# A change to a kernel

A Trainium2 kernel in raw Bass. Each change is traced through the code before it is run; then its result is given, and at the end why.

## The inputs

From the reference program:

~~~python
D_MODEL = 1024
BATCH = 1
SEQ = 512
DEPTH = 2
GRID_W = 64
CTX_LEN = 256
HEAD_DIM = 64
N_MIXERS = 4
GROUP_HEADS = D_MODEL // (N_MIXERS * HEAD_DIM)
GROUP_WIDTH = GROUP_HEADS * HEAD_DIM
KV_HEADS = GROUP_HEADS // 2
KV_WIDTH = KV_HEADS * HEAD_DIM
Q_BLOCK = 128
WINDOW = 128
ROPE_THETA = 10000.0
GLA_DK = HEAD_DIM // 2
GLA_KW = GROUP_HEADS * GLA_DK
GLA_GATE_RANK = 16
GLA_GATE_TAU = 16.0
GLA_CHUNK = 64
MLSTM_CHUNK = 64
D_FF = 4 * D_MODEL
N_MOD = 6
EPS = 1e-6
NEG = -1e30
IN_SPLITS = (GROUP_WIDTH, KV_WIDTH, KV_WIDTH,
             GROUP_WIDTH, KV_WIDTH, KV_WIDTH,
             GLA_KW, GLA_KW, GROUP_WIDTH, GROUP_WIDTH, 2 * GLA_GATE_RANK,
             GROUP_WIDTH, GROUP_WIDTH, GROUP_WIDTH, GROUP_WIDTH,
             2 * GROUP_HEADS, 2 * GROUP_HEADS)
IN_WIDTH = sum(IN_SPLITS)
kernel_name = 'hybrid_parallel_heads_dit_block'
_drawn_inputs = setup_inputs
def setup_inputs(seed: int = 0) -> dict:
    key = jax.random.key(seed)
    ks = jax.random.split(key, 24)
    f32 = jnp.float32
    nrm = lambda k, shape, s: jax.random.normal(k, shape, f32) * s
    D = D_MODEL
    return {
        'x': nrm(ks[0], (BATCH, SEQ, D), 1.0),
        'c': nrm(ks[1], (BATCH, D), 1.0),
        'ctx': nrm(ks[2], (BATCH, CTX_LEN, D), 1.0),
        'c_ctx': nrm(ks[3], (D,), 1.0),
        'w_mod': nrm(ks[4], (DEPTH, D, N_MOD * D), 0.5 * D ** -0.5),
        'b_mod': nrm(ks[5], (DEPTH, N_MOD * D), 0.02),
        'g_norm1': 1.0 + nrm(ks[6], (DEPTH, D), 0.02),
        'g_norm2': 1.0 + nrm(ks[7], (DEPTH, D), 0.02),
        'w_in': nrm(ks[8], (DEPTH, D, IN_WIDTH), D ** -0.5),
        'g_q_a': 1.0 + nrm(ks[9], (DEPTH, HEAD_DIM), 0.02),
        'g_k_a': 1.0 + nrm(ks[10], (DEPTH, HEAD_DIM), 0.02),
        'g_q_b': 1.0 + nrm(ks[11], (DEPTH, HEAD_DIM), 0.02),
        'g_k_b': 1.0 + nrm(ks[12], (DEPTH, HEAD_DIM), 0.02),
        'sink_b': nrm(ks[13], (DEPTH, GROUP_HEADS), 0.5),
        'w_gla_gate': nrm(ks[14], (DEPTH, 2, GLA_GATE_RANK, GLA_KW), GLA_GATE_RANK ** -0.5),
        'b_gla_gate': nrm(ks[15], (DEPTH, 2, GLA_KW), 0.1),
        'g_gla_out': 1.0 + nrm(ks[16], (DEPTH, HEAD_DIM), 0.02),
        'b_mlstm_i': nrm(ks[17], (DEPTH, 2, GROUP_HEADS), 0.1),
        'b_mlstm_f': 3.0 + nrm(ks[18], (DEPTH, 2, GROUP_HEADS), 0.5),
        'g_mlstm_out': 1.0 + nrm(ks[19], (DEPTH, HEAD_DIM), 0.02),
        'w_out': nrm(ks[20], (DEPTH, D, D), D ** -0.5),
        'w_mlp1': nrm(ks[21], (DEPTH, D, D_FF), D ** -0.5),
        'w_mlp2': nrm(ks[22], (DEPTH, D_FF, D), D_FF ** -0.5),
    }
def setup_inputs(seed=0):
    import zlib
    import numpy as np
    out = dict(_drawn_inputs(seed))
    spreads = {}
    factors = {'g_norm1': 6.718,
     'g_norm2': 4.381,
     'g_q_a': 8.0,
     'g_k_a': 8.0,
     'g_q_b': 8.0,
     'g_k_b': 8.0,
     'sink_b': 8.0,
     'b_gla_gate': 8.0,
     'g_gla_out': 8.0,
     'b_mlstm_i': 64.0,
     'g_mlstm_out': 64.0}
    for name, (base, spread) in spreads.items():
        noise = np.random.default_rng([zlib.crc32(name.encode()), seed]).standard_normal(out[name].shape)
        drawn = base * np.exp(spread * noise) if base else spread * noise
        out[name] = __import__('jax').numpy.asarray(drawn.astype(out[name].dtype))
    for name, factor in factors.items():
        out[name] = (out[name] * factor).astype(out[name].dtype)
    return out
~~~

## The kernel

This version passes the check below. Parts that the changes do not touch are left out, as marked.

~~~python
import numpy as np
import concourse.bass as bass
from concourse import mybir
F32 = mybir.dt.float32
F32R = mybir.dt.float32r
BF16 = mybir.dt.bfloat16
U8 = mybir.dt.uint8
ALU = mybir.AluOpType
ACT = mybir.ActivationFunctionType
AX_X = mybir.AxisListType.X
P = 128
D_MODEL = 1024
# ... lines 13 to 18 left out
KD = D_MODEL // P
TILES = T // P
# ... lines 21 to 28 left out
WC = 256
MOD_SLOTS = N_MOD * D_MODEL // WC
IN_SLOTS = 12
OUT_SLOTS = D_MODEL // WC
QUARTERS = 4
BLOCKS = 4
PROJ = IN_SLOTS + OUT_SLOTS
LAYER_SLOTS = PROJ + QUARTERS * 2 * BLOCKS
PHASES = 14
FIRST_MODS = 8
# ... lines 39 to 92 left out
        self.term = None
    def add(self, k=1):
        self.n += k
        return self.at(0)
    def at(self, back):
        v = self.n + back
        return v if self.term is None else self.term + v
# ... lines 100 to 106 left out
        self.term = None
def build(nc, x_in, ctx_in, w_big, w_mod, vecs, consts, gla_gate, rows, out):
    def place(name, off, shape, dt=F32):
        return nc.alloc_sbuf_tensor_at(name, [P] + list(shape), dt, offset=off)
# ... lines 111 to 119 left out
    raw = [keep(f"raw{r}", [KD, WC]) for r in range(2)]
    w_hi = [keep(f"w_hi{r}", [KD, WC], F32R) for r in range(2)]
    w_lo_at = cur[0]
    w_lo = [keep(f"w_lo{r}", [KD, WC], F32R) for r in range(2)]
    w_sum = [place(f"w_sum{r}", w_lo_at + r * KD * WC * 4, [KD, WC]) for r in range(2)]
# ... lines 125 to 164 left out
    TB = T * 4
    RH = cur[0]
    RS = RH + KD * TB
    RU = RS + KD * TB
    RV = RU + 16 * TB
# ... lines 170 to 175 left out
    SLOT = KD * WC * 4
    xin = [place(f"xin{j}", RU + j * D_MODEL * 4, [D_MODEL]) for j in range(TILES)]
# ... lines 178 to 183 stand in the diff
    sqx = [place(f"sqx{j}", RV + j * D_MODEL * 4, [KD, P]) for j in range(2)]
    xout = place("xout", RH, [LAT_TILES, D_MODEL])
    tmp = [place(f"tmp{i}", RV + i * TB, [T]) for i in range(8)]
    ft = [None] * FEATS
    v_ab = place("v_ab", RU + 6 * TB, [TILES, 256])
    for i in range(6):
        ft[i] = place(f"ft{i}", RU + i * TB, [T])
    for i in range(6, FEATS):
        ft[i] = place(f"ft{i}", RU + (i + 2) * TB, [T])
    SPARE = RU + 15 * TB
# ... lines 194 to 197 left out
    yT_hi = place("yT_hi", RU, [KD, T], F32R)
    yT_lo = place("yT_lo", RU + KD * TB, [KD, T], F32R)
    hid_hi = place("hid_hi", RU, [KD, T], F32R)
    hid_lo = place("hid_lo", RU + KD * TB, [KD, T], F32R)
    h_mlp = place("h_mlp", RH, [KD, T])
    hid = place("hid", RU, [KD, T])
# ... lines 204 to 214 left out
    raw21 = place("raw21", RS + SLOT, [KD, WC])
    raw22 = place("raw22", RS + 2 * SLOT, [KD, WC])
# ... lines 217 to 256 left out
    ps = nc.alloc_psum_tensor("ps", [P, 4096], F32)
# ... lines 258 to 263 left out
    def bank(b, a=0, n=512):
        return ps[:, b * 512 + a:b * 512 + a + n]
# ... lines 266 to 269 left out
    S = {}
    def sem(name):
        if name not in S:
            S[name] = nc.alloc_semaphore(name)
        return S[name]
    def tile_landed(name):
        return sem(f"tile_landed{('11', '12', '21', '22').index(name)}")
# ... lines 277 to 290 left out
    def chunk(t, c_):
        return wide(t)[:, :, 256 * c_:256 * c_ + 256]
# ... lines 293 to 363 left out
        at = level_half(bb[d], l, li, d)[:, :, h - 1 if d == 0 else 0]
        return bc(at, h)
    blk = nc.Block()
    with blk:
        @blk.sync
        def _(sp):
# ... lines 370 to 372 left out
            for j in range(TILES):
                src = x_in[cols(j), :] if j < LAT_TILES else ctx_in[cols(j - LAT_TILES), :]
                sp.dma_start(xin[j][:], src).then_inc(sem(f"tile_landed{j}"), 16)
            mods = Tally()
            los, sums, wts = Tally(), Tally(), Tally()
            def load_mod(idx, to=raw[1]):
                if mods.term is not None or mods.n > 0:
                    sp.wait_ge(sem("mod_summed"), mods.at(0))
                sp.dma_start(to[:], idx).then_inc(sem("mod_landed"), 16)
                mods.add()
            def load_w(idx, w):
                if w == PROJ:
                    sp.wait_ge(sem("mw_lo"), 2 * PHASES * (QUARTERS - 1) + 24)
                elif w == MLP_1 + 1:
                    sp.wait_ge(sem("row_done"), ROWS)
                elif w > MLP_1:
                    sp.wait_ge(sem("lo_ready"), wts.at(-1))
                elif w > 0:
                    sp.wait_ge(sem("lo_ready"), w)
                sp.dma_start(raw[raw_of(w)][:], idx).then_inc(landed(w)[0], 16)
# ... lines 393 to 398 left out
            def load_block(name, i, part):
                b = ("11", "12", "21", "22").index(name)
                n = PROJ + part * BLOCKS + b
# ... lines 402 to 406 left out
                sp.dma_start(mlp_raw[name][:], src).then_inc(tile_landed(name), 16)
            def wslot(n):
                return w_big[n].rearrange("p (k m) -> p k m", k=KD)
            def mslot(n):
                return w_mod[n].rearrange("p (k m) -> p k m", k=KD)
            load_w(wslot(0), 0)
# ... lines 413 to 426 stand in the diff
                w0, d0 = l * PROJ, l * LAYER_SLOTS
                for s in range(IN_SLOTS):
                    for m in range(2):
                        if in_mod(l, s + 1, m) is not None:
                            load_mod(mslot(in_mod(l, s + 1, m)))
# ... lines 432 to 441 left out
                if l == 0:
                    load_mod(mslot(out_mod(l, 0)))
# ... lines 444 to 462 left out
                sp.wait_ge(sem("big_done"), slot_done(w0 + IN_SLOTS))
# ... lines 464 to 467 left out
                sp.wait_ge(sem("lo_ready"), PROJ)
# ... lines 469 to 479 left out
                def mlp_loads(i, off, first, last):
# ... lines 481 to 493 left out
                    def op_load(P_, ahead=0):
                        sp.wait_ge(sem("big_done"), bigs.at(2 * op_user_before(P_) + 2 + 2 * PHASES * ahead))
# ... lines 496 to 516 left out
                    sp.wait_ge(sem("mw_sum"), sums.at(4))
# ... lines 518 to 537 left out
                    if not last:
                        sp.wait_ge(sem("mw_sum"), sums.at(8 + 4))
                        block("21", 1, 0)
                        sp.wait_ge(sem("mw_lo"), los.at(PHASES + 10))
                        block("11", 1, 0)
                        sp.wait_ge(sem("mw_lo"), los.at(PHASES + 12))
                        block("12", 1, 0)
                        op_load(0, 1)
                        sp.wait_ge(sem("mw_lo"), los.at(PHASES + 14))
                        block("22", 1, 0)
                        op_load(1, 1)
                        sp.wait_ge(sem("mod_summed"), mods.at(0))
# ... lines 550 to 567 left out
                sp.wait_ge(sem("mw_lo"), 2 * PHASES * (QUARTERS - 1) + 26)
# ... lines 569 to 578 left out
        def _(gp):
            def low(n, r, raw_r=0):
                gp.wait_ge(sem("hi_ready"), n)
                for x in range(LOW_PARTS):
                    ks = slice(x * KD // LOW_PARTS, (x + 1) * KD // LOW_PARTS)
                    ins = nc.gpsimd.tensor_tensor(w_lo[r][:, ks, :], raw[raw_r][:, ks, :],
                                                  w_hi[r][:, ks, :].bitcast(F32), ALU.subtract)
                ins.then_inc(sem("lo_ready"), 1)
# ... lines 587 to 593 left out
            def gla_step(l, q):
                n = n_q(l)
                def exponents(li):
                    ek = eqk[li % 2][:, 1, :]
                    tt = nc.gpsimd.tensor_tensor
                    tt(level_half(ek, l, li, 0), level_ref(l, li, 0), level_half(bb[0], l, li, 0), ALU.subtract)
                    tt(level_half(ek, l, li, 1), level_ref(l, li, 1), level_half(bb[1], l, li, 1),
                       ALU.subtract).then_inc(sem("ek_raw"), 1)
                def decayed_k(li):
                    gp.wait_ge(sem("ek_ready"), 7 * l + li)
                    ek = eqk[li % 2][:, 1, 0:n]
                    nc.gpsimd.tensor_tensor(ek, ft[7][:, 0:n], ek, ALU.mult).then_inc(sem("kl_ready"), 1)
                x = q - LEVELS_AT
                if q == 16:
                    gp.wait_ge(sem("decay_sums"), 2 * TILES * (l + 1))
                    exponents(1)
                elif 0 <= x < 14 and x % 2 == 0:
                    decayed_k(x // 2 + 1)
                elif 0 <= x < 12:
                    li = (x - 1) // 2 + 2
                    if li >= 3:
# ... lines 615 to 622 stand in the diff
                gp.wait_ge(sem("yc_ready"), TILES * l + nj)
                gp.wait_ge(sem("oc_done"), TILES * l + nj)
                nc.gpsimd.tensor_tensor(sq_c[:, 0:nj, :], yc, yc, ALU.mult).then_inc(sem("sqc_ready"), 1)
                gp.wait_ge(sem("gate_ready"), 2 * l + 1)
                gp.wait_ge(sem("sqc_ready"), 2 * l + 1)
                nc.gpsimd.tensor_tensor(yc, yc, ro[:, 0:nj, 0:256], ALU.mult).then_inc(sem("sqc_ready"), 1)
                gp.wait_ge(sem("sqc_ready"), 2 * (l + 1))
                gp.wait_ge(sem("rstdc_ready"), l + 1)
                yc = yc.rearrange("p j (h c) -> p (j h) c", c=64)
                nc.gpsimd.tensor_tensor(yc, yc, bc(ms_c[:, 0:nj * 4], 64), ALU.mult).then_inc(sem("c_ready"), 1)
            def low_ab(l):
                n = n_q(l)
                for k in range(4):
                    gp.wait_ge(sem("y_hi"), 8 * l + k + 1)
                    nc.gpsimd.tensor_tensor(yT_lo[:, k, 0:n], yT_ab[:, k, 0:n], yT_hi[:, k, 0:n].bitcast(F32),
                                            ALU.subtract).then_inc(sem("yab_lo"), 1)
            for l in range(DEPTH):
                if l == 1:
                    low(l * PROJ + 1, 0)
                    gp.wait_ge(sem("h_ready"), KD + 6)
                low(l * PROJ + 2, 1)
# ... lines 644 to 650 stand in the diff
            low(MLP_1 + 2, 1, raw_of(MLP_1 + 1))
            lows(MLP_1 + 2, N_W)
        @blk.scalar
        def _(act):
            big = Tally()
# ... lines 656 to 659 left out
            def split_hi(w, i=None):
                if w >= N_W:
                    return
                land, n = landed(w)
                if i is not None:
                    act.wait_ge(land, i * 64 + n)
                    act.wait_ge(sem("big_done"), i * 16 + slot_done(w - 2))
                else:
                    act.wait_ge(land, n)
                    if PROJ <= w < PROJ + 2:
                        act.wait_ge(sem("big_done"), slot_done(PROJ - 1) + 2 * PHASES * QUARTERS - 2 * (PROJ + 1 - w))
                    elif w >= 2:
                        act.wait_ge(sem("big_done"), slot_done(w - 2))
                nc.scalar.activation(w_hi[w % 2][:], raw[raw_of(w)][:], ACT.Copy).then_inc(sem("hi_ready"), 1)
# ... lines 674 to 687 left out
            for j in range(TILES):
                act.wait_ge(sem("x_trans"), j + 1)
# ... lines 690 to 706 left out
            def norm_mlp(l, n_t):
# ... lines 708 to 728 left out
                for k in range(KD + 1):
# ... lines 730 to 733 left out
                    if k == 4:
                        high_w(1, 0)
# ... lines 736 to 741 stand in the diff
                hn = T_("h")
                t_n, hh_n = T_("t"), T_("h_hi")
                if l == 1 and which == 1:
                    split_hi(PROJ + 1)
# ... lines 746 to 748 left out
                if split is not None:
# ... lines 750 to 773 left out
            def gla_step(l, q):
# ... lines 775 to 891 left out
                            act.wait_ge(sem("big_done"), big.at(0))
# ... lines 893 to 907 left out
                act.wait_ge(sem("big_done"), big.at(0))
# ... lines 909 to 975 left out
            def finish(l):
                n = n_q(l)
                nj = n // P
                def high(k, src, ready):
                    act.wait_ge(*ready)
# ... lines 981 to 990 left out
            def plain_quarter(n_t, w0, i, last):
# ... lines 992 to 995 left out
                for s in range(QW1 + QW2):
                    for m in range(2):
                        g = 2 * s + m
                        big.add()
                        if s < QW1:
                            act.wait_ge(sem("big_done"), big.at(0))
# ... lines 1002 to 1013 left out
            def high_w(P_, c_):
                p, r, part = P_ % 7, P_ % 2, P_ // 7
                if p in (0, 1, 6):
                    name = {0: "11", 1: "12", 6: "22"}[p]
                    act.wait_ge(tile_landed(name), landed_n.at(16 * (part + 1)))
                    src = chunk(mlp_raw[name], c_)
                else:
                    act.wait_ge(sem("mw_sum"), sums.at(8 * part + {2: (3, 4), 3: (5, 7), 4: (1, 2), 5: (6, 8)}[p][c_]))
                    src = chunk(w_sum[r], c_) if p in (2, 3) else chunk(mlp_raw[{4: "11", 5: "12"}[p]], c_)
                act.wait_ge(sem("big_done"), big.at(2 * (P_ - 2) + c_ + 1))
                nc.scalar.activation(chunk(w_hi[r], c_), src, ACT.Copy).then_inc(sem("mw_hi"), 1)
            def mlp_quarter(l, n_t, first, last, norm_next=False):
                h = n_t // 2
                def high_a(P_):
                    p, part = P_ % 7, P_ // 7
                    u = op_user_before(P_)
                    act.wait_ge(sem("big_done"), big.at(2 * u + 2))
# ... lines 1031 to 1034 left out
                    if p in (2, 4, 6):
                        act.wait_ge(sem("t_sum"), tsum.at(t0 + {2: 1, 4: 3, 6: 4}[p]))
                        src = op_t[buf(P_)][:, :, 0:h]
                    elif p == 3:
                        act.wait_ge(sem("t_sum"), tsum.at(t0 + 2))
# ... lines 1040 to 1047 left out
                def past_sums(P_, c_):
                    nh, th = {0: (0, 0), 1: (0, 0), 2: (1, 1), 3: (0, 1), 4: (1, 1), 5: (0, 1), 6: (1, 0)}.get(P_, (0, 0))
                    at = hid[:, 4 * nh + 2 * c_:4 * nh + 2 * c_ + 2, th * h:(th + 1) * h]
                    if P_ in (0, 2, 3):
                        act.wait_ge(sem("big_done"), big.at(2 * P_ + c_ + 1))
                        nc.scalar.activation(at, banks_of(P_, c_, h), ACT.Copy).then_inc(sem("kept"), 1)
                    elif P_ in (1, 4, 5, 6):
                        if P_ == 6:
                            act.wait_ge(sem("big_done"), big.at(2 * P_ + c_ + 1))
# ... lines 1057 to 1061 left out
                def square_x(P_, c_):
# ... lines 1063 to 1066 left out
                    if sq[th]:
                        act.wait_ge(sem("t_sum"), tsum.at(3))
                    if sq[th] and added:
                        act.wait_ge(sem("acc_added"), T_("acc").n + max(1, added - 1))
                    nc.scalar.activation(to, xT[:, 4 * nh + 2 * c_:4 * nh + 2 * c_ + 2, th * h:(th + 1) * h],
# ... lines 1072 to 1078 stand in the diff
                    if norm_next and P_ != 9 and done in LAST_OF_X:
                        square_x(done, 0)
                        square_x(done, 1)
                    if 6 <= P_ < 13:
# ... lines 1083 to 1089 stand in the diff
                    split_hi(PROJ)
                    square_x(13, 0)
                    rstd(slice(HALF, T), bank(5, 0, HALF))
# ... lines 1093 to 1096 left out
            for l in range(DEPTH):
                n_t = T if l == 0 else SEQ
                w0 = l * PROJ
# ... lines 1100 to 1111 left out
                for s in range(OUT_SLOTS):
# ... lines 1113 to 1115 left out
                    elif s == 2 and l == 0:
                        act.wait_ge(sem("big_done"), slot_done(w0 + IN_SLOTS + 2))
# ... lines 1118 to 1122 left out
                if l == DEPTH - 1:
# ... lines 1124 to 1131 left out
                    for i, (k0, k1) in enumerate(OUT_PARTS[:2]):
                        act.wait_ge(sem("x_trans"), TILES + i + 1)
# ... lines 1134 to 1136 left out
                    act.wait_ge(sem("x_trans"), TILES + 3)
# ... lines 1138 to 1162 left out
        def _(dve):
# ... lines 1164 to 1166 left out
            big = Tally()
# ... lines 1168 to 1201 left out
            sum_n = Tally()
            def mod_out(s, i=None, src=bank(6, 0, 4)):
                dve.wait_ge(sem("mod_used"), mod_n.at(FIRST_MODS + 1))
                mod_n.add()
                if i is None and s < MODS_L1:
                    a, b = modall[:, 4 * s:4 * s + 4], lvec(0, LV_BMOD + 2 * s, 2)
                elif i is None:
                    a, b = modall[:, 4 * s:4 * s + 4], vcol[1][:, 2 * (s - MODS_L1):2 * (s - MODS_L1) + 2]
                else:
                    a = modall[:, bass.ds(i * (4 * Q_MODS) + 4 * s, 4)]
# ... lines 1212 to 1219 stand in the diff
            m_first = 2 * (MODS_1 - MOD_SLOTS)
            def row_sum(w, c_, m, i=None):
                at = 2 * (MOD_SLOTS * 2 + m)
                to = modall[:, at:at + 1] if i is None else modall[:, bass.ds(i * (2 * Q_ROWS) + at, 1)]
# ... lines 1224 to 1241 left out
            def low_w0():
                dve.wait_ge(sem("hi_ready"), 1)
                v.tensor_tensor(w_lo[0][:], raw[0][:], w_hi[0][:].bitcast(F32), ALU.subtract).then_inc(sem("lo_ready"), 1)
# ... lines 1245 to 1254 left out
            def norm(l, which, n_t):
# ... lines 1256 to 1258 left out
                def first_rows(j):
                    dve.wait_ge(sem("mod_used"), 2 * j + 2)
                    v.tensor_copy(mod_rows[:, j % 2 * 512:j % 2 * 512 + 512], bank(7)).then_inc(sem("mod_rows_ready"), 1)
                def first_gain(j):
                    dve.wait_ge(sem("mod_cols"), j + 1)
# ... lines 1264 to 1274 left out
                if first:
                    first_rows(0)
# ... lines 1277 to 1284 left out
                def low(k):
                    dve.wait_ge(sem("h_hi_ready"), T_("hhi").add())
                    v.tensor_tensor(h_lo[:, k, 0:n_t], tmp[4 + k % 2][:, 0:n_t], h_hi[:, k, 0:n_t].bitcast(F32),
                                    ALU.subtract).then_inc(sem("h_ready"), 1)
                for k in range(KD):
                    ahead = first and k > 0 and k % 2 == 0
                    if ahead:
                        low(k - 1)
                        first_gain(k // 2)
                    if k >= 2:
# ... lines 1295 to 1318 stand in the diff
                            mod_out(pending)
# ... lines 1320 to 1326 stand in the diff
                            if (s, m) not in FEAT_OF:
                                tokens(l, s, m)
# ... lines 1329 to 1335 stand in the diff
                dve.wait_ge(sem("big_done"), big.at(0))
                j0, n = token_tiles(l, s, m)
# ... lines 1338 to 1349 left out
            def gla_step(l, q):
# ... lines 1351 to 1365 left out
                elif q == 13:
# ... lines 1367 to 1369 left out
                    for d in range(2):
                        v.tensor_copy(dex[:, d, :], ends[d])
                        last = v.tensor_tensor(ex[:, d, :].rearrange("p (j t) -> p j t", t=P), bc(ends[d], P),
                                               bb[d][:].rearrange("p (j t) -> p j t", t=P), ALU.subtract)
                    last.then_inc(sem("ex_raw"), 1)
# ... lines 1375 to 1437 left out
            def states(l, s):
# ... lines 1439 to 1441 left out
                for d in range(2):
                    a, b = ORDER[d][s], ORDER[d][s + 1]
                    last = v.scalar_tensor_tensor(snap[:, d, b, :], snap[:, d, a, :], dex[:, d, a:a + 1],
# ... lines 1445 to 1484 left out
            def mlstm_gates(l, part):
# ... lines 1486 to 1498 left out
                elif part == 1:
# ... lines 1500 to 1504 left out
                    for j in range(TILES):
                        f0, f1 = gates[64:68, cols(j)], gates[96:100, cols(j)][:, ::-1]
                        v.tensor_tensor_scan(f0, one, f0, 0.0, ALU.mult, ALU.add)
                        last = v.tensor_tensor_scan(f1, one1, f1, 0.0, ALU.mult, ALU.add)
                    step(last)
                elif part in (2, 3):
                    if part == 2:
                        step(v.tensor_tensor(r1[R, :], gates[R, :], gates[F, :], ALU.subtract))
                    for s in range(TILES // 2 * (part - 2), TILES // 2 * (part - 1)):
                        for d in range(2):
# ... lines 1515 to 1519 left out
                            last = v.tensor_tensor_scan(m_, a_, a_, mp[r, j:j + 1], ALU.max, ALU.max)
                        step(last)
                        if s < TILES - 1:
                            for d in range(2):
# ... lines 1524 to 1527 left out
                                last = v.tensor_tensor(mp[r, jn:jn + 1], gates[f, e:e + 1], gates[r, e:e + 1], ALU.add)
# ... lines 1529 to 1561 left out
            def attention(l):
# ... lines 1563 to 1566 left out
                def maxima(u, hb):
# ... lines 1568 to 1570 left out
                    ready = sem("nbb_ready" if hb else "nba_ready")
# ... lines 1572 to 1628 left out
            def mlstm(l):
# ... lines 1630 to 1635 left out
                for s in range(TILES):
# ... lines 1637 to 1653 left out
                    for d in range(2):
                        j = ORDER[d][s]
                        if s < TILES - 1:
                            dve.wait_ge(sem("ud_done"), T_("ud").add())
                            for p_ in range(2):
                                last = v.scalar_tensor_tensor(
# ... lines 1660 to 1683 left out
            def finish(l):
# ... lines 1685 to 1687 left out
                def low(k):
                    dve.wait_ge(sem("y_hi"), 8 * l + k + 1)
                    v.tensor_tensor(yT_lo[:, k, 0:n], bank(4 + 2 * (k % 2), 0, n),
                                    yT_hi[:, k, 0:n].bitcast(F32), ALU.subtract).then_inc(sem("y_lo"), 1)
# ... lines 1692 to 1703 left out
                dve.wait_ge(sem("big_done"), big.add())
# ... lines 1705 to 1710 left out
            def plain_quarter(l, n_t):
                def hid_low(m):
                    dve.wait_ge(sem("hid_hi_ready"), T_("hh2").add())
                    v.tensor_tensor(hid_lo[:, m, 0:n_t], tmp[2 + m % 2][:, 0:n_t],
                                    hid_hi[:, m, 0:n_t].bitcast(F32), ALU.subtract).then_inc(sem("hid_ready"), 1)
# ... lines 1716 to 1732 left out
            sums, los, his, ophi, tsum, hsq, kept, xd, land = [Tally() for _ in range(9)]
            land.n = 16
            def norm_mlp(l, n_t):
# ... lines 1736 to 1744 left out
                for k in range(KD):
# ... lines 1746 to 1749 left out
                    if 2 <= k < 6:
                        dve.wait_ge(sem("op_hi"), ophi.n + k - 1)
                        v.tensor_tensor(op_lo[0][:, k - 2, 0:h], h_mlp[:, k - 2, 0:h],
                                        op_hi[0][:, k - 2, 0:h].bitcast(F32), ALU.subtract).then_inc(sem("op_lo"), 1)
# ... lines 1754 to 1762 left out
            def s3(n, c_):
                dve.wait_ge(tile_landed("21"), land.at(16 * (n + 1)))
                dve.wait_ge(sem("mw_lo"), los.at(PHASES * n + c_ + 1))
                at = chunk(raw[0], c_)
                v.tensor_tensor(at, at, chunk(raw21, c_), ALU.subtract).then_inc(sem("mw_sum"), 1)
            def t_sum(l, n_t, part, n, first):
                h = n_t // 2
                src = hid if part else h_mlp
                t0 = 4 if first and part else 0
                if n != 2:
                    P_ = 7 * part + {1: 2, 3: 4, 4: 6}[n]
                    to = op_t[buf(P_)][:, :, 0:h]
                    u = op_user_before(P_)
                    dve.wait_ge(sem("big_done"), big.at(2 * u + 2))
                    if first and 0 <= u < 7:
                        dve.wait_ge(slot_landed(buf(u)), 16 + 32 * (u // 3 + 1))
                if n == 1:
                    if part:
                        dve.wait_ge(sem("hid_sq"), hsq.at(6))
                    else:
                        dve.wait_ge(sem("h_mlp"), T_("hm").n)
                    a, b = part_of(src, 0, 1, n_t), part_of(src, 0, 0, n_t)
                elif n == 2:
                    dve.wait_ge(sem("t_sum"), tsum.at(t0 + 1))
                    to, a, b = t2b[:, :, 0:h], part_of(src, 1, 1, n_t), op_t[buf(7 * part + 2)][:, :, 0:h]
                elif n == 3:
                    a, b = part_of(src, 1, 1, n_t), part_of(src, 0, 1, n_t)
                else:
                    if part:
                        dve.wait_ge(sem("hid_sq"), hsq.at(8))
                    dve.wait_ge(sem("t_sum"), tsum.at(t0 + 3))
                    a, b = part_of(src, 1, 0, n_t), t2b[:, :, 0:h]
                v.tensor_tensor(to, a, b, ALU.subtract).then_inc(sem("t_sum"), 1)
            def low_w(P_, c_):
                p, r = P_ % 7, P_ % 2
                dve.wait_ge(sem("mw_hi"), his.at(2 * P_ + c_ + 1))
                src = chunk(w_sum[r], c_) if p in (2, 3) else chunk(
                    mlp_raw[{0: "11", 1: "12", 4: "11", 5: "12", 6: "22"}[p]], c_)
                v.tensor_tensor(chunk(w_lo[r], c_), src, chunk(w_hi[r], c_).bitcast(F32),
                                ALU.subtract).then_inc(sem("mw_lo"), 1)
            def low_a(l, n_t, P_, first):
                h = n_t // 2
                p, r = P_ % 7, buf(P_)
                dve.wait_ge(sem("op_hi"), ophi.at(4 + P_ if first else P_ - 6))
                lo = op_lo[r][:, :, 0:h]
                if p in (2, 4, 6):
                    src = op_t[r][:, :, 0:h]
                elif p == 3:
                    src = t2b[:, :, 0:h]
                else:
# ... lines 1813 to 1818 stand in the diff
                def evict(P_, c_):
                    if P_ < 7 and P_ not in PAST_SUMS:
                        return
                    dve.wait_ge(sem("big_done"), big.at(2 * P_ + c_ + 1))
# ... lines 1823 to 1827 left out
                    else:
                        nh, th = {7: (0, 0), 8: (0, 0), 9: (1, 1), 10: (0, 1), 11: (1, 1), 12: (0, 1), 13: (1, 0)}[P_]
                        dve.wait_ge(sem("x_done"), xd.at(2 * (P_ - 7) + c_ - 1))
                        for g in (2 * c_, 2 * c_ + 1):
                            k = 4 * nh + g
                            b = g + (4 if P_ % 7 in Y_PHASES else 0)
                            for c_i, t0, t1_ in x_spans(l, th):
                                ins = v.scalar_tensor_tensor(xT[:, k, t0:t1_], bank(b, t0 - th * h, t1_ - t0),
# ... lines 1836 to 1846 stand in the diff
                    s2 = chunk(w_sum[1 - part], c_)
                    v.tensor_tensor(s2, chunk(raw22, c_), chunk(raw[0], c_), ALU.subtract).then_inc(sem("mw_sum"), 1)
                    dve.wait_ge(sem("mw_sum"), sums.at(8 * part + (5, 7)[c_]))
                    dve.wait_ge(sem("mw_lo"), los.at(PHASES * part + 2 + c_ + 1))
                    at = chunk(raw[1], c_)
                    v.tensor_tensor(at, at, s2, ALU.subtract).then_inc(sem("mw_sum"), 1)
# ... lines 1853 to 1864 left out
                def row_pair(r):
                    dve.wait_ge(sem("row_landed"), rowl.at(16 * (r + 1)))
                    for x in range(2):
                        m = m_first + 2 * r + x
                        if last:
                            row_sum(row_m[:, x, :], row_cm[:], m + Q_ROWS * (QUARTERS - 2))
                        else:
                            row_sum(row_m[:, x, :], row_cm[:], m, i)
                rows = bank(7, 0, WC)
# ... lines 1874 to 1886 stand in the diff
                        if first or part:
                            t_sum(l, n_t, part, 3, first)
                    elif p == 4 and (first or part):
                        t_sum(l, n_t, part, 4, first)
                    if P_ == 7:
                        t_sum(l, n_t, 1, 1, first)
                    if after is not None:
# ... lines 1894 to 1902 stand in the diff
                    if after is not None:
                        low_w(after, 1)
                    if P_ == 6 or P_ == 13 and not last:
# ... lines 1906 to 1913 left out
                    evict(P_, 0)
                    if not first and P_ in ROW_SLOTS:
# ... lines 1916 to 1922 stand in the diff
                evict(13, 1)
                mod_result(1)
# ... lines 1925 to 1929 left out
            for l in range(DEPTH):
# ... lines 1931 to 1944 left out
                for k in range(2 * OUT_SLOTS):
# ... lines 1946 to 1953 left out
                    if k == 6 and l == 0:
                        for c_ in range(2):
                            low_w(0, c_)
                            s3(0, c_)
                if l == 0:
                    mod_copy()
                if l == DEPTH - 1:
                    norm(l, 2, n_t)
                    looped = [(big, 16), (T_("relu"), 8), (T_("hh2"), 8), (T_("xd"), 8)]
# ... lines 1963 to 1966 left out
                    for t, per in looped:
                        t.leave(QUARTERS - 1)
# ... lines 1969 to 1975 stand in the diff
                looped = plain + [(mod_n, Q_MODS), (sum_n, Q_MODS)]
                def counted():
# ... lines 1978 to 1996 left out
            dve.wait_ge(sem("x_trans"), TILES + 3)
# ... lines 1998 to 2000 left out
        def _(pe):
# ... lines 2002 to 2013 left out
            for j in range(TILES):
                pe.wait_ge(sem(f"tile_landed{j}"), 16)
# ... lines 2016 to 2019 left out
                ins.then_inc(sem("x_trans"), 1)
            mods, copies, wts = Tally(), Tally(), Tally()
            def mod_rows_of(at, w):
                for k in range(KD):
                    g = k % 4
                    ins = mm(ps[32 * g:32 * g + 32, at:at + WC], csw[:, k, :], w[:, k, :],
                             start=(k < 4), stop=(k >= KD - 4))
                return ins
            def first_rows(j):
                for x in range(2):
                    at = j + x * FIRST_MODS // 2
                    pe.wait_ge(slot_landed(at), 16)
                    mod_rows_of(7 * 512 + x * WC, first_mod[at]).then_inc(sem("mod_used"), 1)
            def first_columns(j):
                pe.wait_ge(sem("mod_rows_ready"), j + 1)
                for x in range(2):
                    for m in range(2):
                        at = 2 * (j + x * FIRST_MODS // 2) + m
                        ins = mm(bank(6, 2 * at, 2), mod_rows[:, (4 * (j % 2) + 2 * x + m) * P:(4 * (j % 2) + 2 * x + m + 1) * P],
                                 row2, start=True, stop=True)
                ins.then_inc(sem("mod_cols"), 1)
            def mod_rows_sum(at=7 * 512 + 256, src=raw[1]):
                pe.wait_ge(sem("mod_landed"), mods.at(1) * 16)
                mod_rows_of(at, src).then_inc(sem("mod_summed"), 1)
            def mod_columns(to=bank(6, 0, 4)):
                mods.add()
                pe.wait_ge(sem("mod_copied"), copies.add())
                pe.wait_ge(sem("mod_out"), mods_out.add())
                for m in range(2):
                    ins = mm(to[:, 2 * m:2 * m + 2], mod_part[:, m * P:(m + 1) * P], row2, start=True, stop=True)
                ins.then_inc(sem("mod_used"), 1)
            mods_out = Tally()
            def passes(r):
# ... lines 2053 to 2064 stand in the diff
                        for q, (w, hl) in enumerate(passes(r)):
                            for a, b in spans:
                                ins = mm(pair(g + m, a, b - a), w[:, k, m * P:(m + 1) * P], mov[hl][:, k, a:b],
                                         start=(k == 0 and q == 0), stop=(k == KD - 1 and q == 2))
                        if k == KD - 1:
                            ins.then_inc(sem("big_done"), 1)
            def feature_group(g, r, m, mov, n_t, ready=None, step=None):
                spans = [(0, SEQ)] + ([(SEQ, T)] if n_t == T else [])
                for k in range(KD):
                    if ready is not None:
                        pe.wait_ge(ready[0], ready[1] + k + 1)
# ... lines 2076 to 2079 left out
                    if k == KD - 1:
                        ins.then_inc(sem("big_done"), 1)
                    if step is not None and k == KD // 2 - 1:
                        gla_step(step[0], step[1])
                if step is not None:
                    gla_step(step[0], step[1] + 1)
# ... lines 2086 to 2109 left out
            def gla_step(l, q):
                if q in (8, 9):
                    d = q - 8
                    if d == 0:
                        pe.wait_ge(sem("ft_ready"), FEATS * l + 3)
                        pe.wait_ge(sem("lay_landed"), 32 * (l + 1))
                    else:
                        pe.wait_ge(sem("pre_ready"), 2 * l + 1)
                    mm(bank(4), wg[:, d, :], ft[12][:, 0:SEQ], start=True, stop=True)
                    mm(bank(5, 0, CTX), wg[:, d, :], ft[12][:, SEQ:T], start=True, stop=True)\
                        .then_inc(sem("pre_done"), 1)
                elif q in (16, 17):
                    d = q - 16
                    pe.wait_ge(sem("kdec_ready"), 2 * l + d + 1)
                    if d == 0:
                        pe.wait_ge(sem("pre_ready"), 2 * (l + 1))
                    else:
                        pe.wait_ge(sem("ktc_ready"), 2 * l + 1)
                    for j in range(TILES):
                        ins = nc.tensor.transpose(bank(4, j * P, P), ex[:, d, cols(j)], ident)
                    ins.then_inc(sem("kt_done"), 1)
                elif q in (18, 19):
                    if q == 18:
                        pe.wait_ge(sem("ktc_ready"), 2 * (l + 1))
                        pe.wait_ge(sem("vt_ready"), 10 * l + 2)
                    elif l == 0:
                        pe.wait_ge(sem("mod_out"), 1 + IN_MODS)
                    inflows(2 * (q - 18))
                    inflows(2 * (q - 18) + 1)
                elif q in (20, 21):
                    if q == 21:
                        pe.wait_ge(sem("snap_ready"), 5 * l + 3)
                        inflows(4)
                    gate_columns(l, q - 20)
                elif 0 <= q - LEVELS_AT < 16:
                    level(l, q - LEVELS_AT)
                elif 16 <= q - LEVELS_AT < 16 + n_q(l) // P // 2:
                    gla_out(l, 2 * (q - LEVELS_AT - 16))
                    gla_out(l, 2 * (q - LEVELS_AT - 16) + 1)
                elif 0 <= q - PREP_AT < 6:
                    turn(l, q - PREP_AT)
                    mean_squares(l, q - PREP_AT)
# ... lines 2152 to 2207 left out
            def in_proj(l):
                h0 = T_("h").n
                pending = False
                for s in range(IN_SLOTS):
                    r = wts.n % 2
                    for m in range(2):
                        if (s, m) not in GROUPS:
                            continue
                        g = group_of(s, m)
# ... lines 2217 to 2223 stand in the diff
                            pe.wait_ge(sem("lo_ready"), wts.add())
                        if s > 0 and g >= 2:
                            pe.wait_ge(*evacuated(l, g - 2))
# ... lines 2227 to 2234 left out
                        else:
# ... lines 2236 to 2244 left out
                            ins.then_inc(sem("big_done"), 1)
# ... lines 2246 to 2408 left out
                    pe.wait_ge(sem("lo_ready"), wts.add())
# ... lines 2410 to 2425 left out
                                    ins.then_inc(sem("big_done"), 1)
# ... lines 2427 to 2447 left out
                    ins.then_inc(sem("x_trans"), 1)
# ... lines 2449 to 2451 left out
                    pe.wait_ge(sem("lo_ready"), wts.add())
# ... lines 2453 to 2480 left out
            def product(P_, n_t, first):
# ... lines 2482 to 2486 left out
                def term(g, k):
# ... lines 2488 to 2519 left out
                    ins.then_inc(sem("big_done"), 1)
# ... lines 2521 to 2609 left out
    at, c = {}, 0
    for n, w in names:
        at[n] = np.arange(c, c + w)
# ... lines 2613 to 2661 left out
def kernel(**inputs):
# ... lines 2663 to 2666 left out
    slots, mods, vrows, gate, row_list = [], [], [a["c"][0].reshape(KD, P), a["c_ctx"].reshape(KD, P)], [], []
# ... lines 2668 to 2700 left out
~~~

## The check

Each version is built for the chip and then run in the instruction-level simulator with its race detector on. The run must end, and the outputs must be finite and agree with the reference within bounds. A version can fail by a data race, a semaphore race, a deadlock, NaN or inf, wrong values, a read of memory that it has not written, or a refusal by the build. The simulator fills memory that was never written with NaN and refuses most reads of bytes that still belong to an earlier tile. The race detector takes semaphore waits and drains, with what follows from them, as order. Queue order serves between TensorE's matmuls and transposes, except in the row-tile case below; on another engine it does not order a compute instruction's write after an earlier compute instruction's read, whatever the distance. It also counts as data races, when nothing orders them, two engines on one PSUM bank and 32-partition quadrant, reads included; two matmuls from different row tiles of one tiling mode into one bank and quadrant; and two Pool instructions in which different Q7 cores both read or both write the same 16 partitions, the cores being counted from each operand's start partition. A wait on an engine's compute instruction covers its earlier compute instructions. Most reads of SBUF or PSUM bytes last written under another tensor's name are refused, padding included.

## Change 1, to the kernel above

~~~diff
--- before.py
+++ after.py
@@ -178,6 +178,7 @@
     first_at = [RS, RS + 2 * SLOT, RU + 3 * SLOT, RU + 5 * SLOT, RS + SLOT, RH + 2 * SLOT, RU + 4 * SLOT, w_lo_at + SLOT]
     first_mod = [place(f"first_mod{j}", a, [KD, WC]) for j, a in enumerate(first_at)]
     cload = place("cload", RU, [C_ALL - C_KEEP])
+    mod_b = place("mod_b", RU + SLOT, [KD, WC])
     vin = place("vin", RH, [P])
     vin1 = place("vin1", RH + P * 4, [P])
     mod_rows = place("mod_rows", RV + 6 * T * 4, [4 * WC])
@@ -413,14 +414,15 @@
             for i in range(FIRST_MODS // 2):
                 for j in (i, FIRST_MODS // 2 + i):
                     sp.dma_start(first_mod[j][:], mslot(j)).then_inc(slot_landed(j), 16)
+            load_mod(mslot(FIRST_MODS))
             load_w(wslot(1), 1)
-            load_mod(mslot(FIRST_MODS))
-            sp.wait_ge(sem("x_trans"), 2)
+            sp.wait_ge(sem("x_trans"), TILES)
+            sp.dma_start(mod_b[:], mslot(FIRST_MODS + 1)).then_inc(sem("mod_landed"), 16)
+            mods.add()
             sp.dma_start(cload[:], consts[:, C_KEEP:C_ALL]).then_inc(sem("masks_landed"), 16)
             sp.wait_ge(sem("cs_ready"), 1)
             sp.dma_start(cs_row.rearrange("o (k p) -> p (o k)", p=P), cs[:, :, 0],
                          allow_slow_non_contiguous=True).then_inc(sem("row_landed"), 16)
-            load_mod(mslot(FIRST_MODS + 1))
             for l in range(DEPTH):
                 sp.dma_start(rowc[:], rows[l:l + 1, :].to_broadcast([P, rows.shape[1]])).then_inc(sem("lay_landed"), 16)
                 sp.dma_start(wg[:], gla_gate[l]).then_inc(sem("lay_landed"), 16)
@@ -615,8 +617,12 @@
                         gp.wait_ge(sem("lev_done"), 16 * l + 2 * (li - 1))
                     exponents(li)
             def in_proj(l):
-                for q in range(4 * IN_SLOTS):
-                    gla_step(l, q)
+                for s in range(IN_SLOTS):
+                    w = l * PROJ + s + 2
+                    for q in range(4 * s, 4 * s + 3):
+                        gla_step(l, q)
+                    low(w + 1, w % 2)
+                    gla_step(l, 4 * s + 3)
             def finish_c(l):
                 nj = n_q(l) // P
                 yc = y_c[:, 0:nj, :]
@@ -644,7 +650,6 @@
                 in_proj(l)
                 finish_c(l)
                 low_ab(l)
-                gp.wait_ge(sem("lo_ready"), l * PROJ + IN_SLOTS + 2)
                 lows(l * PROJ + IN_SLOTS + 2, (l + 1) * PROJ)
             low(MLP_1 + 1, 0, raw_of(MLP_1))
             gp.wait_ge(sem("h_ready"), 2 * KD + 6)
@@ -736,6 +741,8 @@
                 high_w(1, 1)
                 for k in range(KD):
                     modulated(1, k)
+                high_w(2, 0)
+                high_w(2, 1)
                 T_("hm").add(2 * KD)
             def norm(l, which, n_t, x_total, split=None):
                 parts = [(0, 0, SEQ)] + ([(1, SEQ, T)] if n_t == T else [])
@@ -1072,7 +1079,7 @@
                                          ACT.Square).then_inc(sem("sq_ready"), 1)
                     sq[th] += 1
                 for P_ in range(PHASES):
-                    if not (first and P_ == 0) and (P_ + 1 < PHASES or not last):
+                    if not (first and P_ < 2) and (P_ + 1 < PHASES or not last):
                         high_w(P_ + 1, 1)
                     past_sums(P_ - 1, 1)
                     done = 8 if P_ == 10 else P_ - 1
@@ -1083,7 +1090,7 @@
                         high_a(P_ + 1)
                     if P_ < 5 and first:
                         high_a(P_ + 2)
-                    if P_ + 2 < PHASES or not last:
+                    if not (first and P_ == 0) and (P_ + 2 < PHASES or not last):
                         high_w(P_ + 2, 0)
                     past_sums(P_, 0)
                 if norm_next:
@@ -1212,8 +1219,8 @@
                     b = vcol[1][:, bass.ds(i * (2 * Q_MODS) + 2 * (s - MODS_L1), 2)]
                 v.tensor_tensor(a.rearrange("p (m c) -> p m c", c=2), src.rearrange("p (m c) -> p m c", c=2),
                                 bc(b, 2), ALU.add).then_inc(sem("mod_out"), 1)
-            def mod_copy(src=bank(7, 256, WC)):
-                dve.wait_ge(sem("mod_summed"), sum_n.at(1))
+            def mod_copy(src=bank(7, 256, WC), ahead=1):
+                dve.wait_ge(sem("mod_summed"), sum_n.at(ahead))
                 dve.wait_ge(sem("mod_used"), sum_n.at(FIRST_MODS))
                 v.tensor_copy(mod_part[:], src).then_inc(sem("mod_copied"), 1)
                 sum_n.add()
@@ -1295,24 +1302,19 @@
                         dve.wait_ge(sem("h_full"), T_("hf").n + k - 1)
                     v.tensor_tensor(tmp[k % 2][:, 0:n_t], xT[:, k, 0:n_t], tmp[3][:, 0:n_t],
                                     ALU.mult).then_inc(sem("t_ready"), 1)
-                    if first and k % 2 == 0 and k < KD - 2:
-                        first_rows(k // 2 + 1)
+                    if first and k == 0:
+                        first_rows(1)
                     if k >= 1 and not ahead:
                         low(k - 1)
+                    if first and k in (1, 3):
+                        first_rows(2 + k // 2)
                 low(KD - 1)
                 if first:
                     make_masks()
                 T_("hf").add(KD)
-            def low(w):
-                dve.wait_ge(sem("hi_ready"), w + 1)
-                dve.wait_ge(sem("lo_ready"), w)
-                v.tensor_tensor(w_lo[w % 2][:], raw[0][:], w_hi[w % 2][:].bitcast(F32),
-                                ALU.subtract).then_inc(sem("lo_ready"), 1)
             def in_proj(l):
                 pending = None
                 for s in range(IN_SLOTS):
-                    if s >= 1:
-                        low(l * PROJ + s + 1)
                     for m in range(2):
                         q = 4 * s + 2 * m
                         if pending is not None and (s, m) in GROUPS:
@@ -1320,7 +1322,10 @@
                             pending = None
                         if in_mod(l, s, m) is not None:
                             pending = in_mod(l, s, m)
-                            mod_copy()
+                            if s == 0:
+                                mod_copy(bank(7, 256 * (1 - m), WC), 2 - m)
+                            else:
+                                mod_copy()
                         gla_step(l, q)
                         if (s, m) in GROUPS:
                             big.add()
@@ -1329,7 +1334,6 @@
                         row_at(l, q)
                         gla_step(l, q + 1)
                         row_at(l, q + 1)
-                low(l * PROJ + IN_SLOTS + 1)
                 v.memset(vd1[:, :, :, 64:65], 1.0)
             def tokens(l, s, m):
                 g = group_of(s, m)
@@ -1813,6 +1817,11 @@
                     src = part_of(hid if P_ // 7 == 1 else h_mlp, int(p > 0), int(p == 5), n_t)
                 v.tensor_tensor(lo, src, op_hi[r][:, :, 0:h].bitcast(F32),
                                 ALU.subtract).then_inc(sem("op_lo"), 1)
+            def s1(part, c_):
+                dve.wait_ge(tile_landed("22"), land.at(16 * (part + 1)))
+                dve.wait_ge(sem("big_done"), big.at(PHASES * part + c_ + 1))
+                v.tensor_tensor(chunk(w_sum[part], c_), chunk(raw21, c_), chunk(raw22, c_),
+                                ALU.add).then_inc(sem("mw_sum"), 1)
             def mlp_quarter(l, n_t, i, first, last, norm_next=False):
                 h = n_t // 2
                 mt = modt[l][:].rearrange("p (m c) -> p m c", c=2)
@@ -1836,11 +1845,6 @@
                                                              mt[:, 40 + k, c_i:c_i + 1], xT[:, k, t0:t1_],
                                                              ALU.mult, ALU.add)
                         ins.then_inc(sem("x_done"), 1)
-                def s1(part, c_):
-                    dve.wait_ge(tile_landed("22"), land.at(16 * (part + 1)))
-                    dve.wait_ge(sem("big_done"), big.at(PHASES * part + c_ + 1))
-                    v.tensor_tensor(chunk(w_sum[part], c_), chunk(raw21, c_), chunk(raw22, c_),
-                                    ALU.add).then_inc(sem("mw_sum"), 1)
                 def s2_s4(part, c_):
                     dve.wait_ge(sem("big_done"), big.at(PHASES * part + 2 + c_ + 1))
                     dve.wait_ge(sem("mw_sum"), sums.at(8 * part + 2))
@@ -1874,13 +1878,13 @@
                 for P_ in range(PHASES):
                     part, p = P_ // 7, P_ % 7
                     after = P_ + 1 if P_ + 1 < PHASES or not last else None
-                    if first and P_ == 0:
+                    if first and P_ < 2:
                         after = None
                     if P_ >= 1:
                         evict(P_ - 1, 1)
                     if P_ == 8:
                         mod_result(0)
-                    if p == 1:
+                    if p == 1 and not (first and P_ == 1):
                         s1(part, 1)
                     elif p == 2:
                         s2_s4(part, 1)
@@ -1894,9 +1898,9 @@
                         low_w(after, 0)
                     if 6 <= P_ < 13:
                         low_a(l, n_t, P_ + 1, first)
-                    if p == 0 and (first or part):
+                    if p == 0 and part:
                         t_sum(l, n_t, part, 2, first)
-                    if P_ < 5 and first:
+                    if 0 < P_ < 5 and first:
                         low_a(l, n_t, P_ + 2, first)
                     if P_ == 7:
                         mod_copy(rows)
@@ -1916,7 +1920,7 @@
                         row_pair(ROW_SLOTS.index(P_))
                     if P_ == 13:
                         mod_copy(rows)
-                    if p == 0:
+                    if p == 0 and not (first and P_ == 0):
                         s1(part, 0)
                     elif p == 1:
                         s2_s4(part, 0)
@@ -1969,7 +1973,13 @@
                     plain_quarter(l, n_t)
                     continue
                 norm_mlp(l, n_t)
+                s1(0, 0)
+                s1(0, 1)
                 t_sum(l, n_t, 0, 1, True)
+                low_w(2, 0)
+                low_w(2, 1)
+                t_sum(l, n_t, 0, 2, True)
+                low_a(l, n_t, 2, True)
                 xd.n = T_("xd").n
                 plain = [(big, 2 * PHASES), (sums, 16), (los, 2 * PHASES), (his, 2 * PHASES), (ophi, 7), (tsum, 4), (hsq, 8),
                          (kept, 6), (xd, 14), (land, 32)]
@@ -2053,12 +2063,15 @@
                 return ((w_hi[r], 0), (w_hi[r], 1), (w_lo[r], 0))
             def feature_pair(g, r, mov, n_ts, ready, with_mods=False):
                 for k in range(KD):
-                    if with_mods and k in (2, 4):
-                        first_rows(k // 2 + 1)
-                    elif with_mods and k in (3, 5):
-                        first_columns(k // 2 + 1)
+                    if with_mods and k in (0, 2):
+                        first_rows(2 + k // 2)
+                    elif with_mods and k in (1, 3):
+                        first_columns(2 + k // 2)
                     elif with_mods and k == 6:
                         mod_rows_sum()
+                    elif with_mods and k == 7:
+                        pe.wait_ge(sem("mod_landed"), mods.at(2) * 16)
+                        mod_rows_of(7 * 512, mod_b).then_inc(sem("mod_summed"), 1)
                     pe.wait_ge(ready[0], ready[1] + k + 1)
                     for m in range(2):
                         spans = [(0, SEQ)] + ([(SEQ, T)] if n_ts[m] == T else [])
@@ -2217,7 +2230,7 @@
                         has_mod = in_mod(l, s, m) is not None
                         if pending:
                             mod_columns()
-                        if has_mod and (s, m) != (0, 0):
+                        if has_mod and s > 0:
                             mod_rows_sum()
                         pending = has_mod
                         if m == 0:
~~~

### Trace

1. Hunks in order.
- `mod_b` is placed at `RU + SLOT`.
- SP: `load_mod(mslot(FIRST_MODS))` moves before `load_w(wslot(1), 1)`. The wait on `x_trans` becomes `TILES`. A second modulation DMA goes into `mod_b`, also on `mod_landed`.
- Pool: `low(w + 1, w % 2)` joins `in_proj`, and a `lo_ready` wait goes.
- ACT: `high_w(2, 0)` and `high_w(2, 1)` move into `norm_mlp`, and the loop conditions shrink.
- DVE: `mod_copy` gains `ahead`, `first_rows` is reordered, `low` is removed, and slot 0 copies from the two halves of bank 7.
- DVE MLP: `s1`, `low_w(2, *)`, `t_sum` 2 and `low_a` 2 are hoisted before the first quarter.
- PE: `first_rows` and `first_columns` come two k-steps earlier. At k = 7 a product of `mod_b` goes into bank 7, columns 0 to 255, and `(0, 1)` no longer sums rows.

2. Space of `mod_b`. SLOT is 8*256*4 = 8192 bytes, so it covers RU+8192 to RU+16384. `xin[j]` is 4096 bytes, so this is `xin2` and `xin3`. Does the DMA land while the transposes still read them? `sp.wait_ge(sem("x_trans"), TILES)` waits for all six transposes. `first_mod2` begins at RU+24576 and does not overlap. `cload` starts at RU and formerly needed only two tiles transposed; its exact size is in left-out lines. The overwrite of `xin` is ordered.

3. End of life of `mod_b`. `ft[2]` covers RU+6144 to RU+9216 and `ft[5]` ends at RU+18432, so features overwrite it. PE reads it at k = 7 before the last projection matmuls, which carry `big_done`. An eviction waiting on `big_done` therefore covers the read. Only `mod_b` names the bytes between its DMA and that read in the printed lines.

4. Semaphore of the two modulation loads. The old SP code called `load_mod` twice. The second call had `mods.n` = 1 and so waited on `mod_summed` >= 1, meaning PE had already passed its wait on `mod_landed` >= 16. The new code issues:
- `load_mod(mslot(FIRST_MODS))` into `raw[1]`, `mod_landed` +16, with no wait because `mods.n` is 0;
- `load_w(wslot(1), 1)`, which waits `lo_ready` >= 1;
- the wait `x_trans` >= 6;
- `sp.dma_start(mod_b[:], mslot(FIRST_MODS + 1)).then_inc(sem("mod_landed"), 16)`.

Does either wait imply that the first DMA landed? `lo_ready` = 1 comes from DVE's `low_w0`, which follows `hi_ready` for weight slot 0. `x_trans` comes from PE transposes that wait on `tile_landed{j}`. Neither chain touches `mod_landed`.

5. The consumer. At k = 6, `mod_rows_sum()` waits `mods.at(1) * 16` with PE's `mods.n` = 0, so >= 16, then reads `raw[1]`. At k = 7 it waits `mods.at(2) * 16` = 32. Could k = 6 pass on increments of the second DMA? The Trainium skill, in its DMA page, says that a semaphore counts up to sixteen engines finishing separately, and that two DMAs in flight on one semaphore can together fill a threshold before the earlier has landed. Being on the same SP queue is no help: completion is not FIFO per issuing engine. For example, 9 of the first and 7 of the second give 16, while seven engines' part of `raw[1]` is still missing.

6. Can PE's position before k = 6 rescue this? Through k = 5 it waits on `slot_landed`, `mod_rows_ready`, and the feature input's `ready` counter. None descends from `mod_landed`. Nor is there a wait that delays SP's second DMA until PE passes the wait for 16. So the wait for 16 can be met by different increments. The wait for 32 is sound alone, but comes after the `raw[1]` read.

7. Later loads. SP's next `load_mod` has `mods.n` = 2 and waits `mod_summed` >= 2, so both products are done. The fault is limited to the opening pair.

8. Bank 7. Does the k = 7 product damage the k = 6 result? The group in columns 256 to 511 has finished, and clearing written bits leaves its data. DVE waits `mod_summed` >= 2 for m = 0 (`ahead` 2, `sum_n` 0) and >= 2 for m = 1 (`ahead` 1, `sum_n` 1). Both PE writes thus precede the first DVE read. The sources are columns 256 and 0, in load order.

9. Reordered rows. PE issues `first_rows(2)` at k = 0 and `first_rows(3)` at k = 2, with columns at 1 and 3. DVE calls `first_rows(1)` at k = 0, 2 at k = 1 after `low(0)`, and 3 at k = 3. At DVE k = 1 it needs `mod_used` >= 6, which PE gives before waiting for feature 0. At k = 3 it needs 8, given after feature 1, which `low(1)` at k = 2 supplied. No cycle appears. `first_rows(3)` writes the second half of `mod_rows` after `first_gain(1)` has waited `mod_cols` >= 2. PE's call of `first_columns(1)` lies in left-out lines.

10. Pool low parts. For s = 0, w = l*PROJ+2; for s = 5, +7; for s = 11, +13. The removed DVE calls covered +2 to +12 in the loop and +13 after it, so the counts agree. `gp.wait_ge(sem("hi_ready"), n)` with n = w+1 follows ACT's wait for `slot_done(w - 2)`, protecting `w_lo[w % 2]`. Both operands are in SBUF, legal for Pool. The removed `lo_ready` wait concerned DVE increments that now come from Pool itself.

11. MLP hoist. `s3` gives `mw_sum` 1 and 2, and the hoisted `s1` gives 3 and 4, what `high_w(2, *)` expects. `w_sum[0]` aliases `w_lo[0]`; `s1` still waits for product 0 through `big.at(c_ + 1)`. `low_w(2, *)` waits `his.at(5)` and `his.at(6)`, supplied by ACT at the end of its `norm_mlp`. `low_a(2)` waits `ophi.at(6)`; ACT supplies it with `high_a(2)` in its phase 0, needing only the earlier `t_sum` 1 among DVE's sums. The loop conditions skip exactly those hoisted calls. No missing increment or cycle shows.

12. Weighing. The shared `mod_landed` is the first fault on the timeline and exists on every schedule, because no edge orders the first DMA's completion before the second's issue. The unsafe `raw[1]` read is its consequence, but the ambiguous wait is the primary defect. The forecast is that the detector reports a semaphore race on the wait for 16. The remaining doubt is whether it treats two SP DMAs on one semaphore as ambiguous.

Verdict before the run: it fails with a semaphore race (chance of passing: 13 in 100).

### Result

The version failed with a data race.

~~~text
PsumBankConflict: PSUM bank conflict (core 0): DVE READ(ps) and the earlier PE WRITE(ps) both use PSUM bank 6, partitions 0-31, and nothing orders them: the earlier instruction is PE instruction #124 and engine DVE is only synchronized with PE instructions through #108.
Prior Instruction I-6692 :  PE Matmult out=[dt.float32@ps_set+3098:[[4096, 128], [1, 2]]] in=[dt.float32@cst_58_set+1420:[[1424, 128], [1, 2]], dt.float32@mod_rows_111_set+384:[[1024, 128], [1, 128]]] start_tensor_calc=True stop_tensor_calc=True tile_size=(128, 128) tile_position=(0, 0)  update:S[mod_cols]++1
Current Instruction I-3231 : DVE TensorTensor wait:S[mod_cols]>=2 out=[dt.float32@modall_69_set+4:[[192, 128], [1, 4]]] in=[dt.float32@ps_set+3076:[[4096, 128], [1, 4]], dt.float32@vcol0_66_set+18:[[87, 128], [1, 2], [0, 2]]] op=AluOpType.add 
~~~

## Trying a fix

The DVE read starts at column 3076, bank 6 column 4: it is `first_gain(1)`, which waits `mod_cols` >= 2. The PE write at 3098 is bank 6 column 26, so `at` = 13, hence `x` = 1, `m` = 1 and `j` = 2 in `first_columns(2)`. That call waits only for `mod_rows_ready` >= 3. Formerly DVE gave this in `first_rows(2)` after `first_gain(1)`; the changed `if first and k in (1, 3):` gives it at k = 1, while the gain comes at k = 2. `first_rows(3)` and `first_gain(2)` have the same slip. Each gain must precede the next `mod_rows_ready`. Placing the rows directly behind the gain supplies both orders and leaves the gain in place. Step 4's ambiguous `mod_landed` wait for 16 is a separate fault: PE must wait for 32 before reading `raw[1]`.

~~~diff
--- before.py
+++ after.py
@@ -1299,4 +1299,6 @@
                         low(k - 1)
                         first_gain(k // 2)
+                        if k < KD - 2:
+                            first_rows(k // 2 + 1)
                     if k >= 2:
                         dve.wait_ge(sem("h_full"), T_("hf").n + k - 1)
@@ -1307,6 +1309,4 @@
                     if k >= 1 and not ahead:
                         low(k - 1)
-                    if first and k in (1, 3):
-                        first_rows(2 + k // 2)
                 low(KD - 1)
                 if first:
@@ -2069,7 +2069,7 @@
                         first_columns(2 + k // 2)
                     elif with_mods and k == 6:
-                        mod_rows_sum()
+                        pe.wait_ge(sem("mod_landed"), mods.at(2) * 16)
+                        mod_rows_of(7 * 512 + 256, raw[1]).then_inc(sem("mod_summed"), 1)
                     elif with_mods and k == 7:
-                        pe.wait_ge(sem("mod_landed"), mods.at(2) * 16)
                         mod_rows_of(7 * 512, mod_b).then_inc(sem("mod_summed"), 1)
                     pe.wait_ge(ready[0], ready[1] + k + 1)
~~~

PE now writes `first_columns(2)` and `first_columns(3)` only after the preceding gain has read bank 6. PE at k = 1 waits for DVE at k = 2, which needs `low(1)` and `first_columns(1)`, so no cycle appears. The wait for 32 counts both loads, and later loads follow `mod_summed` >= 2. The counts are unchanged. The main risk is a second fault in the Pool low parts or the hoisted MLP sums, whose neighbours are partly left out. Chance of passing: 72 in 100.

The patched version passed the check.

The run confirms the bank 6 cure and that no second fault stops the check; the patched version was not run on a chip. The patch gives up DVE's rows at k = 1 and 3, and the first product now waits for `mod_b` too. "Each gain must precede the next `mod_rows_ready`" is too strong: a later feature wait before `first_columns` would order them as well. "PE must wait for 32" is also too strong: holding back the second DMA until PE has passed the wait for 16, or until the first DMA has landed, would do as well. PE's call of `first_columns(1)` stands in left-out lines, so the claim that no cycle appears rested on them until the run ended. The `mod_landed` hunk was not tested alone.

## Why change 1 failed

The rule that decides is PSUM access by bank and quadrant, with reads included, so different columns do not help. It is stated in the check and in the Trainium skill's PSUM page. By that page a chip raises `PSUM_COLLISION` and may return wrong data when the accesses overlap: real harm, not run.

Before the change `first_columns(2)` also stood at PE k = 3, behind the wait for the third feature, which likely rests on DVE's `low(2)`.

The trace in hindsight. Step 9 went wrong. It noted "columns at 1 and 3" but tested only counters, `mod_rows` and cycles; its "No cycle appears" does not settle bank order. Bank 6, written by `first_columns` and read by `first_gain`, was never examined. Setting DVE's order of rows and gains against PE's wait on `mod_rows_ready` would have shown the gap. Step 8 checked bank 7 only.

Step 12 wrongly ranked `mod_landed` first. Steps 4 to 6 argue that hazard well: the second load's increments are ordered neither after the wait for 16 nor after the first load's. No run reported it, so the runs do not settle how the check treats it. In the patched version PE waits once for 32, which counts both loads in full, before it reads `raw[1]`.

To carry over. When PSUM producers are moved earlier beside another engine's reader, check every bank they write against that reader's position, by bank and quadrant rather than by column. A counter raised before the read does not order the write after it.
